# A hybrid RWKV, retention and feed-forward layer for prompt and samples

A Trainium2 kernel in Tile, and a series of changes to it. Each change is traced through the code, then its result is given.

`main` walks the weight stream in the order of `steps()`: each 512-column block is loaded by DMA, rounded by ScalarE into `hi`, and its remainder is written by VectorE into `lo`. Every step issues three matmuls, hi by xh, hi by xl and lo by xh, into one PSUM bank, and the finished bank, or an SBUF copy of it, goes to the job's `post` generator. The input operand of all projections except down, which reads `acts`, lives in `self.xh` and `self.xl`, first filled by `convert`, then by `prep` for the out jobs and by `hn` for the gate and up jobs. `Plan` interleaves the generators with `main`; a draft `Step` records the decisions and buffer lifetimes, and the final `Step` replays them with scratch tiles placed in two arenas. The framework derives the semaphores from the accesses in program order, and `need`, `ready` and `self.done` fix that order where Python must wait.

## The inputs

The reference program's inputs, by name, type and shape:

~~~text
x_prompt: float32 [1, 256, 2048]
x_sample: float32 [8, 4, 2048]
state_shift: float32 [1, 8, 3360]
state_rwkv: float32 [1, 8, 16, 64, 64]
state_ret: float32 [1, 8, 4, 256, 256]
meta_tokens: float32 [16, 2048]
norm_mix: float32 [1, 2048]
w_in: float32 [1, 2048, 7456]
rwkv_mu: float32 [1, 3360]
rwkv_w0: float32 [1, 1024]
rwkv_w2: float32 [1, 64, 1024]
rwkv_a0: float32 [1, 1024]
rwkv_a2: float32 [1, 64, 1024]
rwkv_g2: float32 [1, 160, 1024]
rwkv_kk: float32 [1, 1024]
rwkv_ka: float32 [1, 1024]
rwkv_rk: float32 [1, 16, 64]
rwkv_ln_w: float32 [1, 1024]
rwkv_ln_b: float32 [1, 1024]
w_out: float32 [1, 2048, 2048]
norm_ffn: float32 [1, 2048]
w_gate: float32 [1, 2048, 5632]
w_up: float32 [1, 2048, 5632]
w_down: float32 [1, 5632, 2048]
norm_final: float32 [2048]
~~~

## The kernel

This version passes the check below. Parts that the changes do not touch are left out, as marked.

~~~python
import math
import numpy as np
import concourse.bass as bass
import concourse.tile as tile
from concourse import mybir
F32 = mybir.dt.float32
F32R = mybir.dt.float32r
I32 = mybir.dt.int32
AF = mybir.ActivationFunctionType
ALU = mybir.AluOpType
AX = mybir.AxisListType
P = 128
D = 2048
KT = D // P
SEQ = 256
META = 16
NB = 8
NS = 4
T = META + SEQ + NB * NS
XW = T + 16
TO = SEQ + NB * NS
NP = META + SEQ
TP = NP + NB * (NS + 1)
RW = 1024
RCOLS = 3 * RW + 64 + 64 + 160
NPAIR = 8
RH = 4
RD = 256
FF = 5632
FT = FF // P
FSTEP = 4
PAST = 2048
RMS_EPS = 1e-6
GN_EPS = 64e-5
EXPH = math.exp(-0.5)
UB = [0, 16, 80, 144, 208]
NU = 5
ACC = 2
LATE = 20000
WARM = 10
BRIDGE = 4
WR = 5
WCOLS = 512
WS = 5
PAIRS = 2
PMAX = 3
AHEAD = 2
RETS = 2
RAHEAD = 3
RSTART = (3, 5, 6, 6)
ORDER = "p0 p1 g0 p2 r0 p3 p4 g1 p5 r1 p6 g2 p7 g3 r2 r3"
PV = {}
_o = 0
for _n, _w in [("mul", 3), ("muk", 8), ("mur", 8), ("muv", 8), ("w0", 8), ("a0", 8), ("kk", 8), ("ka", 8),
               ("rk", 8), ("lnw", 8), ("lnb", 8), ("gmix", 16), ("gffn", 16), ("gfin", 16)]:
    PV[_n] = _o
    _o += _w
NPV = _o
CV = {}
_o = 0
for _n, _w in [("id", 128), ("blk", 128), ("mar", 256), ("lvl", 2 * 64), ("m16", 64), ("i16", 16), ("h16", 32), ("h32", 128), ("rst", TP),
               ("bm128", 8), ("ks", 12), ("kss", 4), ("qs", 128), ("own", 256), ("sel", 32)]:
    CV[_n] = _o
    _o += _w
NCV = _o
LASTK = T - P
KEYS = ((0, META, SEQ, 0), (P, P, NP - P, SEQ), (LASTK, 2 * P, T - 2 * P, SEQ + NP - P))
RMW = SEQ + NP - P + T - 2 * P
ROOM = 33040
GAP = 56
WIDE = 4200
FREE, GAPS, TRIES = 800.0, (2000.0, 1000.0, 500.0, 200.0, 50.0, 0.0), 12
def zcols():
    lora = 3 * RW
    tiles = [np.arange(lora, lora + 128), np.arange(lora + 128, lora + 256), np.arange(lora + 256, lora + 288)]
    for p in range(NPAIR):
        for base in (RW, 0, 2 * RW):
            tiles.append(base + p * P + np.arange(P))
    ev, od = np.arange(0, RD, 2), np.arange(1, RD, 2)
    for h in range(RH):
        for g in (0, 1):
            b = RCOLS + g * RW + h * RD
            tiles += [b + ev, b + od]
        b = RCOLS + 2 * RW + h * RD
# ... lines 85 to 89 left out
def sequence():
    seq = [("in", i) for i in range(3)]
    for what in ORDER.split():
        h = int(what[1])
        at, n = {"p": (3 + 3 * h, 3), "r": (27 + 6 * h, 6), "g": (51 + 2 * h, 2)}[what[0]]
        seq += [("in", at + i) for i in range(n)]
    seq += [("out", half, m) for half in range(2) for m in range(KT)]
    gu = lambda f: [("gate", f), ("up", f)]
    seq += sum([gu(f) for f in range(FSTEP)], [])
    for f0 in range(0, FT, FSTEP):
        f1 = min(f0 + FSTEP, FT)
        nxt = range(f1, min(f1 + FSTEP, FT))
        seq += sum([gu(f) for f in nxt[:1]], []) + [("down", f0, m) for m in range(KT)]
        seq += sum([gu(f) for f in nxt[1:]], [])
    return seq
def steps():
    seq = sequence()
    first = []
    for k in range(KT):
        first += [(key, k) for key in seq[:2]]
        if k % 4 == 3:
            first += [(seq[2], i) for i in range(k - 3, k + 1)]
    return first + [(key, k) for key in seq[3:] for k in range(extent(key)[0])]
def extent(key):
    if key[0] == "down":
        return min(FSTEP, FT - key[1]), P
    return 8 if key[0] == "out" else KT, 32 if key == ("in", 2) else P
def constants():
    f = np.float32
# ... lines 119 to 127 left out
    for n in (16, 32):
        lv.append(((s // (2 * n) == t // (2 * n)) & ((s // n) % 2 == 0) & ((t // n) % 2 == 1)).astype(f))
    put("lvl", np.concatenate(lv, 1))
    q = np.arange(64)[None, :]
# ... lines 132 to 140 left out
    put("rst", np.tile(rst, (P, 1)))
# ... lines 142 to 150 left out
    for h in range(RH):
        pw = lambda d: np.where(d >= 0, np.exp((lg[h] * np.maximum(d, 0).astype(f)).astype(f)), 0).astype(f)
        for i, (k0, q0, n, o) in enumerate(KEYS):
            last = i == 2
            ks[:, h, i] = np.where(new if last else True, pw(NP - 1 - k0 - r) / 16, 0)
            n = n - 32 if last else n
            m = pw(q0 + np.arange(n)[None, :] - k0 - r[:, None]) / 16
            rm[h, :, o:o + n] = np.where(new[:, None], m, 0) if last else m
        rm[h, P - 32:, RMW - 32:] = np.where(bb[:, None] == bb[None, :], pw(tt[None, :] - tt[:, None]) / 16, 0)
        kss[P - 32:, h] = pw(3 - tt) / 16
# ... lines 161 to 163 left out
    put("qs", np.tile(qs.reshape(1, 128), (P, 1)))
    put("own", np.tile((np.arange(8)[:, None] == bb[None, :]).astype(f).reshape(1, 256), (P, 1)))
    put("sel", (r[:, None] % 32 == np.arange(32)[None, :]).astype(f))
    pos = np.concatenate([np.arange(NP), np.tile(PAST + np.arange(NS), NB)]).astype(f)
    lin = np.append(np.arange(RD // 2 - 1, dtype=f) * f(1 / (RD // 2 - 1)), f(1.0)).astype(f)
    inv = (f(1.0) / (f(10000.0) ** lin)).astype(f)
    ang = (inv[:, None] * pos[None, :]).astype(f).astype(np.float64)
# ... lines 171 to 173 left out
def pack(x_prompt, x_sample, state_shift, state_rwkv, state_ret, meta_tokens, norm_mix, w_in,
# ... lines 175 to 215 left out
    lw[:, 0], lw[:, 1] = np.tile(a(rwkv_w2)[0], (2, 1)), np.tile(a(rwkv_a2)[0], (2, 1))
    lw[:, 2], lw[:96, 3] = a(rwkv_g2)[0][:P], np.tile(a(rwkv_g2)[0][P:], (3, 1))
# ... lines 218 to 232 left out
OUTS = {"y": (P, KT, TO), "sh": (P, 27, 9), "rwp": (NPAIR, P, 64), "rws": (NPAIR, P, NB, 64),
# ... lines 234 to 246 left out
    def undo(r):
        z = np.zeros(r.shape[:-3] + (RD, RD), f)
        z[..., 0::2, :] = r[..., 0, :, :]
        z[..., 1::2, :] = r[..., 1, :, :]
        return z
# ... lines 252 to 258 left out
    def __init__(self, plan, eng, name):
        self._plan, self._eng, self._name = plan, eng, name
    def __getattr__(self, what):
        f = getattr(self._eng, what)
        def call(*a, **k):
            self._plan.book(self._name, what, a, k)
            return self._plan.keep(f(*a, **k))
        return call
class Plan:
# ... lines 268 to 282 left out
    def decide(self, f):
        if not self.draft:
            return self.log.pop(0)
        self.log.append(f())
        return self.log[-1]
    def follows(self, name, old):
        uses = self.uses.get(old, [])
        if uses:
            _, done, by, _ = max(uses, key=lambda u: u[1])
            self.uses[name] = [((0, P, 0, 1 << 30), done, by, True)]
    @staticmethod
    def box(x):
        (pitch, rows), *free = x.ap
        p, f = divmod(x.offset, pitch)
        return p, p + rows, f, f + 1 + sum((n - 1) * abs(s) for s, n in free)
# ... lines 298 to 367 left out
    def array(self, what, out, w, x, ready):
# ... lines 369 to 382 left out
        self.idle += max(0.0, ready - at)
        if ready > at + 20 and w.dtype != F32R:
            dur += 90
        at = max(at, ready)
# ... lines 387 to 390 left out
    def add(self, gen, rank, ready=None):
        self.made += 1
        self.streams.append([rank, self.made, self.clock["PE"] if ready is None else ready, gen])
        self.streams.sort(key=lambda s: s[:2])
    def pick(self, over):
        now = self.clock["PE"]
        s = next((s for s in self.streams if s[2] <= now), None)
        if s is None and over:
            assert self.streams, "nothing left to wait for"
            s = min(self.streams, key=lambda s: s[2])
        return s[1] if s else 0
    def step(self, s):
        self.end = s[2]
        try:
            next(s[3])
            s[2] = self.end if self.end > s[2] else max(s[2], self.clock["PE"]) + 300
        except StopIteration:
            self.streams.remove(s)
    def run(self, main):
        over = blocked = False
        while self.streams or not over:
            number = self.decide(lambda: self.pick(over or blocked))
            blocked = False
            if number:
                self.step(next(s for s in self.streams if s[1] == number))
                continue
            try:
                blocked = not next(main)
            except StopIteration:
                over = True
class Room:
    def __init__(self):
        self.spans, self.index, self.places, self.size, self.taken = [], {}, None, 0, 0
    def note(self, ap, size):
        self.index[ap.name] = len(self.spans)
        self.spans.append([size, None, 0, 0.0, 0.0])
    def use(self, x, count, at, done):
        i = self.index.get(getattr(x, "name", None))
        if i is None:
            return
        span = self.spans[i]
        if span[1] is None:
            span[1], span[3] = count, at
        span[2], span[4] = count, max(span[4], done)
    def place(self, limit):
        best = None
        for gap in GAPS:
            for key in (lambda n, a, b, *_: (-n, a), lambda n, a, b, *_: (-n * (b - a), a), lambda n, a, b, *_: (a - b, -n),
                        lambda n, a, b, *_: (-n // 256, a - b), lambda n, a, b, *_: (-n // 512, a)):
                order = sorted((i for i, span in enumerate(self.spans) if span[1] is not None), key=lambda i: key(*self.spans[i]))
                for _ in range(TRIES):
                    found = self.pack(order, limit, gap)
# ... lines 443 to 451 left out
    def pack(self, order, limit, gap):
        done, places, lack, end = [], [0] * len(self.spans), 0.0, 0
        for i in order:
            size, a, b, at, until = self.spans[i]
            size = -(-size // 8) * 8
            near = []
            for o, n, c, d, s, u in done:
                if a <= d and c <= b:
                    near.append((o, o + n, -1.0))
                else:
                    free = max(0.0, at - u if d < a else s - until)
                    if free < 2000.0:
                        near.append((o, o + n, free))
            near.sort()
            best = None
            for o in sorted({0, *(e for _, e, _ in near)}):
                if o + size > limit:
                    break
                free = min((f for s, e, f in near if s < o + size and o < e), default=2000.0)
                if free > -1.0 and (best is None or free > best[0]):
                    best = free, o
                    if free >= gap:
# ... lines 474 to 477 left out
            places[i] = best[1]
            end = max(end, best[1] + size)
            done.append((best[1], size, a, b, at, until))
        return lack, end, places
    def take(self, size):
        i = self.taken
        assert self.spans[i][0] == size
        self.taken += 1
        return self.places[i]
class Job:
    def __init__(self, key, xs, post, cols=(0, T), need=None, ready=None, prep=None):
        self.key, self.xs, self.post, self.cols = key, xs, post, cols
        self.need, self.ready, self.prep = need, ready, prep
class Step:
    def __init__(self, tc, I, O, ctx, rooms, draft, log):
        self.tc, self.nc, self.I, self.O = tc, tc.nc, I, O
        self.rooms, self.draft = rooms, draft
        pool = lambda n, b, **k: ctx.enter_context(tc.tile_pool(name=n, bufs=b, **k))
        self.cp = pool("const", 1)
        self.wp = pool("weights", 1)
        self.mp = pool("scratch", 1)
        self.ap_ = pool("acc", ACC, space=bass.MemoryType.PSUM)
        self.pp = pool("psum", 8 - ACC, space=bass.MemoryType.PSUM)
        self.n, self.tags = 0, {}
        self.plan = pl = Plan(self.nc, rooms, draft, log, (lambda i: i) if draft else tc.keep_in_program_order)
        self.sp = pl.sp
        if not draft:
            self.arena = {dt: self.mp.tile([P, r.size + (GAP if dt == F32 else 0)], dt, tag=f"arena_{dt}", name=f"arena_{dt}")
                          for dt, r in rooms.items()}
        self.pe, self.dve, self.act, self.pool = pl.pe, pl.dve, pl.act, pl.pool
        pl.outside = {v.name for v in (*I.values(), *O.values())}
        self.outs = []
        self.live = 0
        self.done = set()
    def put(self, dst, src):
        self.outs.append((self.plan.clock["PE"] + LATE, dst, src))
    def flush(self, all=False):
        due = lambda: sum(all or at <= self.plan.clock["PE"] for at, _, _ in self.outs)
        for _ in range(self.plan.decide(due)):
            _, dst, src = self.outs.pop(0)
            self.sp.dma_start(dst, src)
    def t(self, shape, tag, dt=F32, bufs=None, pool=None):
        self.n += 1
        if pool is not None:
            ap = pool.tile(shape, dt, tag=tag, name=f"{tag}_{self.n}", **({} if bufs is None else {"bufs": bufs}))
            if tag in ("mm", "acc"):
                self.plan.banks.add(ap.name)
            old = self.tags.setdefault(tag, [])
            old.append(ap.name)
            n = {"mm": 8 - ACC, "acc": ACC}.get(tag, bufs)
            if n and len(old) > n:
                self.plan.follows(ap.name, old[-1 - n])
            return ap
        size = math.prod(shape[1:])
        if self.draft:
            ap = self.mp.tile(shape, dt, tag=f"t{self.n}", name=f"{tag}_{self.n}")
            self.rooms[dt].note(ap, size)
            return ap
        o = self.rooms[dt].take(size)
        flat = self.arena[dt][:shape[0], o:o + size]
        if len(shape) > 2:
            names = "abcde"[:len(shape) - 1]
            flat = flat.rearrange(f"p ({' '.join(names)}) -> p {' '.join(names)}", **dict(zip(names, shape[1:])))
        return flat
    def ps(self):
        return self.t([P, 512], "mm", pool=self.pp)
    def pv(self, name, i=0):
        c = PV[name] + i
        return self.pvt[:, c:c + 1]
    def cv(self, name, w, p0=0, p1=P):
        return self.cst[p0:p1, CV[name]:CV[name] + w]
    def load(self, part=1):
        n = WCOLS // part
        i, o = divmod(self.loaded, WCOLS)
        if o == 0:
            self.raws.append(self.t([P, WCOLS], "wr", pool=self.wp, bufs=WR))
        self.sp.dma_start(self.raws[-1][:, o:o + n], self.I["big"][i, :, o:o + n])
        self.loaded += n
    def cast(self, parts=1):
        hi = self.t([P, 512], "wh", F32R, pool=self.wp, bufs=WS)
        lo = self.t([P, 512], "wl", F32R, pool=self.wp, bufs=WS)
        o = self.halved % WCOLS
        raw = self.raws[0][:, o:o + 512]
        n = 512 // parts
        part = [slice(c * n, (c + 1) * n) for c in range(parts)]
        for c in part:
            self.act.copy(hi[:, c], raw[:, c])
        self.halves.append((hi, lo))
        self.rests.append((lo, [(lo[:, c], raw[:, c], hi[:, c]) for c in part]))
        self.halved += 512
        if o + 512 == WCOLS:
            self.raws.pop(0)
    def rest(self):
        for _, parts in self.rests:
            for r in parts:
                self.dve.tensor_sub(*r)
        self.rests = []
    def main(self, jobs):
        total = self.I["big"].shape[0] * WCOLS
        at = 0
        accs = {}
        for key, k in steps():
            j = jobs[key]
            K, m = extent(key)
            n = j.cols[1] - j.cols[0]
            if k == 0:
                while self.live == ACC or j.need is not None and not j.need():
                    yield False
                self.flush()
                if j.prep is not None:
                    j.prep()
                if at:
                    accs[key] = self.t([P, 512], "acc", pool=self.ap_)
                    self.live += 1
                else:
                    accs[key] = self.first = self.ps()
            acc = accs[key]
            o = at % 512
            if o == 0:
                starting = self.converted < KT
                self.convert(k + 1)
                while self.loaded < min(total, at + WR * WCOLS):
                    self.load()
                while self.halved < min(total, at + (1 if starting else WS - 1) * 512):
                    self.cast(1 if at > 512 else 2)
                hi, lo = self.halves.pop(0)
                if self.rests and self.rests[0][0] is lo:
                    self.rest()
            if o == 256:
                self.rest()
            self.convert(k + 3)
            xh, xl = (v[:, j.cols[0]:j.cols[1]] for v in j.xs[k])
            self.pe.matmul(acc[:m, :n], hi[:, o:o + m], xh, start=k == 0, stop=False)
            self.pe.matmul(acc[:m, :n], hi[:, o:o + m], xl, start=False, stop=False)
            self.pe.matmul(acc[:m, :n], lo[:, o:o + m], xh, start=False, stop=k == K - 1)
            at += m
            if k == K - 1:
                del accs[key]
                self.plan.add(self.evacuate(j, acc), 0, self.plan.clock["PE"] + 250)
            yield True
    def evacuate(self, j, acc):
        if j.ready is not None and j.ready not in self.done:
            n = j.cols[1] - j.cols[0]
            m = extent(j.key)[1]
            raw = self.t([P, n], "raw")
            self.act.copy(raw[:m], acc[:m, :n])
            self.live -= acc is not self.first
            yield
            while j.ready not in self.done:
                yield
            yield from j.post(raw)
            return
        post = j.post(acc)
        more = next(post, self) is not self
        self.live -= acc is not self.first
        if more:
            yield
            yield from post
    def hn(self, m):
        hm, gm = self.ht[m // 4][:, m % 4, :], self.pv("gffn", m)
        self.act.activation(self.xh[:, m, :TO], hm, AF.Copy, scale=gm)
        self.dve.scalar_tensor_tensor(self.xl[:, m, :TO], hm, gm, self.xh[:, m, :TO], op0=ALU.mult, op1=ALU.subtract)
    def rsqrt(self, src, scale, eps, floor=None, out=None):
        dve, act = self.dve, self.act
        m, n = src.shape
        x = self.t([m, n], "rsx")
        y = out if out is not None else self.t([m, n], "rsy")
        a = self.t([m, n], "rsa")
        wide = n > 64
        if floor is not None:
            dve.tensor_scalar(x, src, floor, None, op0=ALU.max)
        elif wide:
            act.activation(x, src, AF.Identity, scale=scale, bias=self.eps[eps][:m])
            yield
        else:
            dve.tensor_scalar(x, src, scale, eps, op0=ALU.mult, op1=ALU.add)
        dve.tensor_scalar(a.bitcast(I32), x.bitcast(I32), 1, None, op0=ALU.logical_shift_right)
        yield
        dve.tensor_scalar(y.bitcast(I32), a.bitcast(I32), -1, 0x5F1FFFF9, op0=ALU.mult, op1=ALU.add)
        for c, d in (0.703952253, 2.38924456), (0.5, 3.0):
            if wide:
                yield
                act.activation(a, y, AF.Square)
                yield
                dve.scalar_tensor_tensor(a, a, -c, x, op0=ALU.mult, op1=ALU.mult)
            else:
                dve.tensor_mul(a, x, y)
                yield
                dve.scalar_tensor_tensor(a, a, -c, y, op0=ALU.mult, op1=ALU.mult)
            dve.scalar_tensor_tensor(y, a, c * d, y, op0=ALU.add, op1=ALU.mult)
        yield
        return y
    def start(self):
        I = self.I
        self.pvt = self.t([P, NPV], "pv", pool=self.cp)
        self.ones = self.t([P, P], "ones", pool=self.cp)
        self.dve.memset(self.ones, 1.0)
        self.omu = self.t([P, 46], "omu", pool=self.cp)
        self.eps = {}
        for c, e in enumerate((RMS_EPS, GN_EPS, 4 * RMS_EPS), 27):
            self.eps[e] = self.omu[:, c:c + 1]
            self.pool.memset(self.eps[e], e)
        xh, xl = self.xh, self.xl
        warm = self.t([P, 1], "warm")
        self.act.activation(warm, self.ones[:, :1], AF.Tanh)
        gx = self.t([P, KT + KT * T], "xr")
        self.gx = gx[:, :KT]
        xr = self.xr = gx[:, KT:].rearrange("p (k t) -> p k t", t=T)
        x = lambda a, b: self.sp.dma_start(xr[:, a:b], xT(I)[:, a:b, :])
        self.sp.dma_start(gx[:, :KT + T], I["xT"][:, :KT + T])
        self.load(2)
        x(1, 2)
# ... lines 690 to 694 left out
        self.load(2)
        for k in range(4, KT, 2):
            self.load()
            x(k, k + 2)
# ... lines 699 to 702 left out
    def convert(self, n):
        xh, xl, xr = self.xh, self.xl, self.xr
        for k in range(self.converted, min(n, KT)):
            gm = self.gx[:, k:k + 1]
            self.act.activation(xh[:, k, :], xr[:, k, :], AF.Copy, scale=gm)
            self.dve.scalar_tensor_tensor(xl[:, k, :], xr[:, k, :], gm, xh[:, k, :], op0=ALU.mult, op1=ALU.subtract)
            self.converted += 1
            if self.converted == KT:
                self.plan.add(self.constants(), 0)
    def constants(self):
# ... lines 713 to 716 left out
        self.sp.dma_start(self.shin, I["shift"])
        self.cst = self.t([P, NCV], "cst", pool=self.cp)
        self.sp.dma_start(self.cst, I["cst"])
        for g in range(0, KT, 4):
            self.act.activation(xr[:, g:g + 4], xr[:, g:g + 4], AF.Square)
            if g % 8:
# ... lines 723 to 733 left out
        self.dve.tensor_mul(self.csr, self.csr, self.rstd1[:, None, :].to_broadcast([P, 2, T]))
        self.shout = self.t([P, 27, 9], "shout", pool=self.cp)
        self.pool.memset(self.shout, 0.0)
        self.half = self.t([P, 4, 8], "half", pool=self.cp)
        for i, n in enumerate(("w0", "a0", "ka")):
            self.dve.tensor_scalar(self.half[:, i, :], self.pvt[:, PV[n]:PV[n] + 8], 0.5, None, op0=ALU.mult)
        self.dve.tensor_scalar(self.half[:, 3, :], self.pvt[:, PV["ka"]:PV["ka"] + 8], -0.5, 1.0,
                               op0=ALU.mult, op1=ALU.add)
        self.dve.tensor_scalar(self.omu[:, :27], self.pvt[:, :27], -1.0, 1.0, op0=ALU.mult, op1=ALU.add)
        self.done.add("const")
    def mixed(self, acc, i, tag, mu, m=P, c0=0):
# ... lines 745 to 765 left out
        return o
    def z_job(self, i, post, need=None, c0=0):
        return Job(("in", i), self.xs, post, cols=(c0, T), need=need, ready="const")
    def lora_post(self, i):
        act, dve = self.act, self.dve
        def post(acc):
            if i == 0:
                x = yield from self.mixed(acc, 0, "wa", ("mul", 0))
                act.activation(x[:64], x[:64], AF.Tanh)
                yield
                w, a = self.xw = self.t([P, TP], "xw", F32R), self.t([P, TP], "xa", F32R)
                act.copy(w[:64], x[:64])
                act.copy(a[64:], x[64:])
                yield
                dve.tensor_sub(w[64:], x[:64], w[:64])
                dve.tensor_sub(a[:64], x[64:], a[64:])
                self.done.add(("lora", i))
                return
            m = P if i == 1 else 32
            g = yield from self.mixed(acc, i, f"gm{i}", ("mul", i), m, META - 2)
            x = self.t([P, TO], f"gd{i}")
            act.activation(x[:m, :SEQ], g[:m, META:NP], AF.Tanh, scale=0.5)
            act.activation(four(x[:m, SEQ:]), smp(g[:m]), AF.Tanh, scale=0.5)
            yield
            dve.tensor_scalar(x[:m], x[:m], 0.5, 0.5, op0=ALU.mult, op1=ALU.add)
            yield
            if i == 1:
                hl = self.xg = self.t([P, 2, TO], "xg", F32R)
                act.copy(hl[:, 0, :], x)
                yield
                dve.tensor_sub(hl[:, 1, :], x, hl[:, 0, :])
            else:
                hl = self.xg3 = self.t([P, TO], "xg3", F32R)
                act.copy(hl[:32], x[:32])
                act.copy(hl[64:96], x[:32])
                yield
                dve.tensor_sub(hl[32:64], x[:32], hl[:32])
            self.done.add(("lora", i))
        return post
    def lora_weights(self, p, half, z):
        act, dve = self.act, self.dve
        lw = self.t([P, 2, P], "lw")
# ... lines 808 to 818 left out
    def pair_jobs(self, p):
        z = {}
        def post(name, i):
            def f(acc):
                if name == "k":
                    self.plan.add(self.lora_weights(p, 0, z), 0)
                z[name] = yield from self.mixed(acc, i, "z" + name, ("mu" + name, p), c0=META - 2 if name == "r" else 0)
                if name == "v":
                    self.plan.add(self.pair(p, z), 1 + p)
            return f
# ... lines 829 to 973 left out
    def bonus(self, bon, r, kf, v, rkb):
        rkc = self.t([P, TO], "rkc")
        self.dve.tensor_mul(rkc[:, :SEQ], r[:, META:NP], kf[:, META:NP])
        self.dve.tensor_mul(four(rkc[:, SEQ:]), smp(r), smp(kf))
        yield
        pq = self.ps()
        self.pe.matmul(pq[:, :TO], rkb, rkc, start=True, stop=True)
        yield
        self.dve.tensor_mul(bon[:, :SEQ], pq[:, :SEQ], v[:, META:NP])
        self.dve.tensor_mul(four(bon[:, SEQ:]), four(pq[:, SEQ:TO]), smp(v))
# ... lines 984 to 1053 left out
        def spread(c):
            dve.tensor_mul(tn.rearrange("p u h (q c) -> p u (h q) c", c=32), c[:, :, None, :].to_broadcast([P, n, 4, 32]),
                           h32[:, None, :, :].to_broadcast([P, n, 4, 32]))
# ... lines 1057 to 1145 left out
        def part(a, q, s):
            o0, n = parts[q, s]
            return a[:, o0:o0 + n].rearrange("p (b k i) -> p b k i", b=NB, k=2)
        def each(a, s):
            return a[:, :, s:s + 1][:, :, :, None].to_broadcast([P, NB, 2, 4 - s])
# ... lines 1151 to 1251 left out
        def v_post(e):
            def f(acc):
                if e == 0:
                    r[2] = self.t([P, 2, T], "rv")
                dve.tensor_mul(r[2][:, e, :], acc[:, :T], self.rstd1)
                yield
                if e:
                    self.plan.add(self.ret(h, r[0], r[1], r[2]), 20 + h)
            return f
# ... lines 1261 to 1277 left out
        def states():
            for _ in range(2):
                s0 = self.t([P, 2, 2, RD], "s0r")
                self.sp.dma_start(s0, self.I["s0r"][h, len(s0s)])
                s0s.append(s0)
# ... lines 1283 to 1395 left out
    def gate_jobs(self, h):
        def post(e):
            def f(acc):
                g = self.t([P, TO], "gate")
                self.dve.tensor_mul(g, acc[:, :TO], self.rstd1[:, META:T])
                yield
                t = self.t([P, TO], "gtan")
                self.act.activation(t, g, AF.Tanh, scale=0.5)
                yield
                self.dve.scalar_tensor_tensor(t, t, 1.0, g, op0=ALU.add, op1=ALU.mult)
                self.gates[h, e] = t
                yield
                if e:
                    yield from self.ret_out(h)
            return f
        return [Job(("in", 51 + 2 * h + e), self.xs, post(e), cols=(META, T)) for e in range(2)]
    def ret_out(self, h):
        if h not in self.on or (h, 1) not in self.gates:
            return
        on = self.on.pop(h)
        for e in range(2):
            t = self.gates[h, e]
            self.dve.tensor_mul(t, t, on[:, e, :])
            self.os[8 + 2 * h + e] = t
            self.done.add(("o", 8 + 2 * h + e))
            yield
    def sumsq(self, ssq, src, first):
        if first:
            self.act.activation(ssq, src, AF.Square)
        else:
            sq = self.t([P, TO], "sq2")
            self.act.activation(sq, src, AF.Square)
            yield
            self.dve.tensor_add(ssq, ssq, sq)
    def rstd_from(self, ssq, more=None):
        ps = self.ps()
        n = TO // 3
        for c in range(3):
            self.pe.matmul(ps[:n, c:c + 1], ssq[:, c * n:(c + 1) * n], self.ones[:, :1], start=True, stop=more is None)
            if more is not None:
                self.pe.matmul(ps[:n, c:c + 1], more[:, c * n:(c + 1) * n], self.ones[:, :1], start=False, stop=True)
        if more is None:
            yield
            rs = yield from self.rsqrt(ps[:n, :3], 1.0 / D, RMS_EPS)
        else:
            self.bridge(1)
            yield
            rs = self.t([n, 3], "rsz")
            self.act.activation(rs, ps[:n, :3], AF.Sqrt, scale=1.0 / D, bias=self.eps[RMS_EPS][:n])
            yield
            self.dve.reciprocal(rs, rs)
# ... lines 1447 to 1453 left out
    def bridge(self, n=BRIDGE):
        pt = self.ps()
        for _ in range(n):
            self.pe.matmul(pt[:, :P], self.ones, self.ones, start=True, stop=True)
    def out_jobs(self, half):
        dve, act = self.dve, self.act
        def post(m):
            def f(acc):
                if half == 0 and m % 4 == 0 and m < 12:
                    residual(m + 4)
                if half and m == 0:
                    self.ssq2 = self.t([P, TO], "ssq2")
                hm = self.ht[m // 4][:, m % 4, :]
                dve.tensor_add(hm, hm, acc[:, :TO])
                if not half:
                    return
                yield
                if m < 8:
                    self.hn(m)
                if m == KT - 1:
                    for i in range(8, KT):
                        self.hn(i)
                    self.done.add("hs")
                yield from self.sumsq(self.ssq2, hm, m == 0)
                if m == KT - 1:
                    yield
                    rstd = yield from self.rstd_from(self.ssq2)
                    self.rstd2 = self.t([P, TO], "rstd")
                    act.copy(self.rstd2, rstd)
                    self.done.add("rstd2")
            return f
        ks = range(8 * half, 8 * half + 8)
        def residual(m):
            ht = self.t([P, 4, TO], "ht")
            self.sp.dma_start(ht, xT(self.I)[:, m:m + 4, META:])
            self.ht.append(ht)
        def prep():
            if half == 0:
                residual(0)
            for k in ks:
                act.copy(self.xh[:, k, :TO], self.os[k])
                dve.tensor_sub(self.xl[:, k, :TO], self.os[k], self.xh[:, k, :TO])
        need = lambda: all(("o", k) in self.done for k in ks)
        return [Job(("out", half, m), self.xs[8 * half:], post(m), cols=(0, TO),
                    need=None if m else need, prep=None if m else prep) for m in range(KT)]
    def ffn_jobs(self):
        dve, act = self.dve, self.act
        hold = {}
        def gu_post(f, f0, up, acts, last):
            def g(acc):
                t = self.t([P, TO], "fu" if up else "fg")
                dve.tensor_mul(t, acc[:, :TO], self.rstd2)
                yield
                if not up:
                    act.activation(t, t, AF.Silu)
                    hold[f] = t
                    return
                while f not in hold:
                    yield
                dve.tensor_mul(t, t, hold.pop(f))
                yield
                hl = self.t([P, 2, XW], "act", F32R)[:, :, :TO]
                act.copy(hl[:, 0, :], t)
                yield
                dve.tensor_sub(hl[:, 1, :], t, hl[:, 0, :])
                acts[f - f0] = hl[:, 0, :], hl[:, 1, :]
                if last:
                    self.done.add(("act", f))
            return g
        def down_post(m, fin):
            def g(acc):
                hm = self.ht[m // 4][:, m % 4, :]
                if fin and m == KT - 1:
                    sq = self.t([P, TO], "sq2")
                    third = [slice(c * TO // 3, (c + 1) * TO // 3) for c in range(3)]
                    for c in third:
                        dve.tensor_add(hm[:, c], hm[:, c], acc[:, c])
                    for c in third:
                        act.activation(sq[:, c], hm[:, c], AF.Square)
                    self.bridge()
                    yield
                    yield from self.final(sq)
                    return
                dve.tensor_add(hm, hm, acc[:, :TO])
                if fin:
                    if m == 0:
                        self.ssq3 = self.t([P, TO], "ssq3")
                        root = self.t([P, 1], "root")
                        act.activation(root, self.ones[:, :1], AF.Sqrt)
                    yield
                    yield from self.sumsq(self.ssq3, hm, m == 0)
                    yield
                    act.activation(hm, hm, AF.Copy, scale=self.pv("gfin", m))
            return g
        jobs = []
        for f0 in range(0, FT, FSTEP):
            f1 = min(f0 + FSTEP, FT)
            acts = {}
            for f in range(f0, f1):
                for up, name in enumerate(("gate", "up")):
                    jobs.append(Job((name, f), self.xs, gu_post(f, f0, up, acts, f == f1 - 1), cols=(0, TO),
                                    need=lambda: "hs" in self.done, ready="rstd2"))
            for m in range(KT):
                jobs.append(Job(("down", f0, m), acts, down_post(m, f1 == FT), cols=(0, TO),
                                need=lambda f=f1 - 1: ("act", f) in self.done))
        return jobs
    def final(self, sq):
        rstd = yield from self.rstd_from(self.ssq3, sq)
        hm = self.ht[-1][:, 3, :]
        self.act.activation(hm, hm, AF.Copy, scale=self.pv("gfin", KT - 1))
        for m, n in [(0, 1), (1, 1)] + [(m, 2) for m in range(2, KT, 2)]:
            h = self.ht[m // 4][:, m % 4:m % 4 + n, :]
            self.dve.tensor_mul(h, h, rstd[:, None, :].to_broadcast([P, n, TO]))
            self.sp.dma_start(self.O["y"][:, m:m + n, :], h)
    def build(self, gam4):
        self.gam4 = gam4
        self.shifts = 0
        self.os, self.on, self.gates, self.ht, self.xs_of = [None] * KT, {}, {}, [], {}
        self.xh = self.t([P, KT, XW], "xh", F32R, pool=self.cp)[:, :, :T]
        self.xl = self.t([P, KT, XW], "xl", F32R, pool=self.cp)[:, :, :T]
        self.xs = [(self.xh[:, k, :], self.xl[:, k, :]) for k in range(KT)]
        jobs = [self.z_job(i, self.lora_post(i), c0=META - 2 if i else 0) for i in range(3)]
        for h in range(NPAIR):
            jobs += self.pair_jobs(h)
        for h in range(RH):
            jobs += self.ret_jobs(h) + self.gate_jobs(h)
        jobs += self.out_jobs(0) + self.out_jobs(1) + self.ffn_jobs()
        jobs = {j.key: j for j in jobs}
        self.raws, self.halves, self.rests, self.loaded, self.halved = [], [], [], 0, 0
        self.start()
        self.plan.run(self.main(jobs))
        self.flush(all=True)
HALF = (slice(0, 64), slice(64, P))
def xT(I):
    return I["xT"][:, KT:].rearrange("p (k t) -> p k t", t=T)
def smp(a):
    return a[:, NP:TP].rearrange("p (b c) -> p b c", c=5)[:, :, 1:]
def two(a, u):
    return a[:, u:u + 2].rearrange("p u c -> p (u c)")
def flat(a, u):
    return a[:, u].rearrange("p h c -> p (h c)")
def four(a):
    return a.rearrange("p (b c) -> p b c", c=4)
def body(tc, I, O):
    from contextlib import ExitStack
    gam4 = constants()[3]
    rooms = {F32: Room(), F32R: Room()}
    nc = draft(I, O)
    log = []
    Step(tile.TileContext(nc[0]).__enter__(), nc[1], nc[2], ExitStack(), rooms, True, log).build(gam4)
    rooms[F32R].place(WIDE)
    rooms[F32].place(ROOM - rooms[F32R].size)
    with ExitStack() as ctx:
        Step(tc, I, O, ctx, rooms, False, log).build(gam4)
def draft(I, O):
    import concourse.bacc as _bacc
    nc = _bacc.Bacc("TRN2", target_bir_lowering=False, num_devices=1)
    new = lambda d, kind: {k: nc.dram_tensor(k + "_draft", v.shape, F32, kind=kind).ap() for k, v in d.items()}
    return nc, new(I, "ExternalInput"), new(O, "ExternalOutput")
def kernel(**inputs):
    import concourse.bacc as _bacc
    from concourse.bass_utils import run_bass_kernel_spmd as _run
    arrays = pack(**inputs)
    nc = _bacc.Bacc("TRN2", target_bir_lowering=False, num_devices=1)
    I = {k: nc.dram_tensor(k, v.shape, mybir.dt.from_np(v.dtype), kind="ExternalInput").ap() for k, v in arrays.items()}
    O = {k: nc.dram_tensor("out_" + k, s, F32, kind="ExternalOutput").ap() for k, s in OUTS.items()}
    with tile.TileContext(nc) as tc:
        body(tc, I, O)
    r = _run(nc, [arrays], core_ids=[0])
    return unpack({k: r.results[0]["out_" + k] for k in OUTS})
~~~

## The check

Each version is built for the chip and then run in the instruction-level simulator with its race detector on. The run must end, and the outputs must be finite and agree with the reference within bounds. A version can fail by a data race (a PSUM bank conflict among them), a semaphore race, a deadlock, NaN or inf, wrong values, a read of memory that it has not written, or a refusal by the build. The simulator fills memory that was never written with NaN and refuses most reads of bytes that still belong to an earlier tile. Tile gives a tile its slot at its first write; tiles of one tag take their slots in the order in which the code first writes them, while other ready work may be reordered; a deadlock over slots is found when the kernel is built.

## Change 1, to the kernel above

~~~diff
--- before.py
+++ after.py
@@ -63,6 +63,8 @@
     CV[_n] = _o
     _o += _w
 NCV = _o
+SHIFT_X = [20] * KT
+SHIFT_A = [20] * 11
 LASTK = T - P
 KEYS = ((0, META, SEQ, 0), (P, P, NP - P, SEQ), (LASTK, 2 * P, T - 2 * P, SEQ + NP - P))
 RMW = SEQ + NP - P + T - 2 * P
@@ -493,6 +495,7 @@
         self.tc, self.nc, self.I, self.O = tc, tc.nc, I, O
         self.rooms, self.draft = rooms, draft
         pool = lambda n, b, **k: ctx.enter_context(tc.tile_pool(name=n, bufs=b, **k))
+        self.lp = pool("lows", 1)
         self.cp = pool("const", 1)
         self.wp = pool("weights", 1)
         self.mp = pool("scratch", 1)
@@ -555,7 +558,7 @@
         self.loaded += n
     def cast(self, parts=1):
         hi = self.t([P, 512], "wh", F32R, pool=self.wp, bufs=WS)
-        lo = self.t([P, 512], "wl", F32R, pool=self.wp, bufs=WS)
+        lo = self.t([P, 512], "wl", F32R, pool=self.lp, bufs=WS)
         o = self.halved % WCOLS
         raw = self.raws[0][:, o:o + 512]
         n = 512 // parts
@@ -635,8 +638,9 @@
             yield from post
     def hn(self, m):
         hm, gm = self.ht[m // 4][:, m % 4, :], self.pv("gffn", m)
-        self.act.activation(self.xh[:, m, :TO], hm, AF.Copy, scale=gm)
-        self.dve.scalar_tensor_tensor(self.xl[:, m, :TO], hm, gm, self.xh[:, m, :TO], op0=ALU.mult, op1=ALU.subtract)
+        xh, xl = self.xf[m]
+        self.act.activation(xh, hm, AF.Copy, scale=gm)
+        self.dve.scalar_tensor_tensor(xl, hm, gm, xh, op0=ALU.mult, op1=ALU.subtract)
     def rsqrt(self, src, scale, eps, floor=None, out=None):
         dve, act = self.dve, self.act
         m, n = src.shape
@@ -1491,10 +1495,11 @@
             if half == 0:
                 residual(0)
             for k in ks:
-                act.copy(self.xh[:, k, :TO], self.os[k])
-                dve.tensor_sub(self.xl[:, k, :TO], self.os[k], self.xh[:, k, :TO])
+                xh, xl = self.xf[k]
+                act.copy(xh, self.os[k])
+                dve.tensor_sub(xl, self.os[k], xh)
         need = lambda: all(("o", k) in self.done for k in ks)
-        return [Job(("out", half, m), self.xs[8 * half:], post(m), cols=(0, TO),
+        return [Job(("out", half, m), self.xf[8 * half:], post(m), cols=(0, TO),
                     need=None if m else need, prep=None if m else prep) for m in range(KT)]
     def ffn_jobs(self):
         dve, act = self.dve, self.act
@@ -1512,7 +1517,8 @@
                     yield
                 dve.tensor_mul(t, t, hold.pop(f))
                 yield
-                hl = self.t([P, 2, XW], "act", F32R)[:, :, :TO]
+                s = SHIFT_A[f0 // FSTEP]
+                hl = self.t([P, 2, XW], "act", F32R)[:, :, s:s + TO]
                 act.copy(hl[:, 0, :], t)
                 yield
                 dve.tensor_sub(hl[:, 1, :], t, hl[:, 0, :])
@@ -1551,7 +1557,7 @@
             acts = {}
             for f in range(f0, f1):
                 for up, name in enumerate(("gate", "up")):
-                    jobs.append(Job((name, f), self.xs, gu_post(f, f0, up, acts, f == f1 - 1), cols=(0, TO),
+                    jobs.append(Job((name, f), self.xf, gu_post(f, f0, up, acts, f == f1 - 1), cols=(0, TO),
                                     need=lambda: "hs" in self.done, ready="rstd2"))
             for m in range(KT):
                 jobs.append(Job(("down", f0, m), acts, down_post(m, f1 == FT), cols=(0, TO),
@@ -1569,8 +1575,10 @@
         self.gam4 = gam4
         self.shifts = 0
         self.os, self.on, self.gates, self.ht, self.xs_of = [None] * KT, {}, {}, [], {}
-        self.xh = self.t([P, KT, XW], "xh", F32R, pool=self.cp)[:, :, :T]
-        self.xl = self.t([P, KT, XW], "xl", F32R, pool=self.cp)[:, :, :T]
+        xh = self.t([P, KT, XW], "xh", F32R, pool=self.cp)
+        xl = self.t([P, KT, XW], "xl", F32R, pool=self.cp)
+        self.xh, self.xl = xh[:, :, :T], xl[:, :, :T]
+        self.xf = [(xh[:, k, s:s + TO], xl[:, k, s:s + TO]) for k, s in enumerate(SHIFT_X)]
         self.xs = [(self.xh[:, k, :], self.xl[:, k, :]) for k in range(KT)]
         jobs = [self.z_job(i, self.lora_post(i), c0=META - 2 if i else 0) for i in range(3)]
         for h in range(NPAIR):
~~~

The change moves the `wl` tiles to a new pool `lows` and lets the out, gate and up jobs and the `act` tiles use column windows shifted by `SHIFT_X` and `SHIFT_A`. Two things are to be checked: whether every reader of `self.xf` and `acts` takes exactly the columns its writer filled, inside `XW`, and whether `lo` in `lows` keeps the slot order that `cast` and `rest` rely on.

`XW` is 320 and `TO` is 288, so a shift of 20 gives columns 20 to 307 of each slice. `prep` writes both members of `self.xf[k]` for `range(8 * half, 8 * half + 8)`, and the out job takes `self.xf[8 * half:]` with `cols=(0, TO)` and eight steps. `hn` writes `self.xf[m]` for 0 to 15, and gate and up read the same sixteen views. `f0 // FSTEP` runs from 0 to 10, inside the eleven entries of `SHIFT_A`, and `acts` stores the halves of the very `hl` that was filled. Each reader therefore takes exactly its writer's columns.

`lo` keeps the tag `wl` and `bufs=WS`, five slots. Its first write is the `tensor_sub` in `rest`, which follows `self.rests`, filled in cast order. In block b, `main` casts up to `at + 4 * 512`, that is blocks b to b+3. The tile of b+3 takes the slot of b-2, whose matmuls were issued earlier. No `lo` waits for a later matmul.

Verdict: it passes the check.

Result: the version passed the check.

## Change 2, to the kernel above

~~~diff
--- before.py
+++ after.py
@@ -607,9 +607,18 @@
                 self.rest()
             self.convert(k + 3)
             xh, xl = (v[:, j.cols[0]:j.cols[1]] for v in j.xs[k])
-            self.pe.matmul(acc[:m, :n], hi[:, o:o + m], xh, start=k == 0, stop=False)
-            self.pe.matmul(acc[:m, :n], hi[:, o:o + m], xl, start=False, stop=False)
-            self.pe.matmul(acc[:m, :n], lo[:, o:o + m], xh, start=False, stop=k == K - 1)
+            hx, hy, ly = ((hi, xh), (hi, xl), (lo, xh))
+            three = (hx, hy, ly)
+            to = [acc]
+            if key[0] in ("gate", "up"):
+                three = ((hx, hy, ly), (hx, ly, hy), (ly, hx, hy), (hy, hx, ly))[key[1] % 4]
+            elif key[0] == "down" and key[1] // FSTEP % 2:
+                if k == 0:
+                    self.second[key] = self.ps()
+                to = [acc, self.second[key]]
+            last = [3 * K - len(to) + i for i in range(len(to))]
+            for i, (w, x) in enumerate(three, 3 * k):
+                self.pe.matmul(to[i % len(to)][:m, :n], w[:, o:o + m], x, start=i < len(to), stop=i in last)
             at += m
             if k == K - 1:
                 del accs[key]
@@ -1520,7 +1529,7 @@
                 if last:
                     self.done.add(("act", f))
             return g
-        def down_post(m, fin):
+        def down_post(m, fin, f0):
             def g(acc):
                 hm = self.ht[m // 4][:, m % 4, :]
                 if fin and m == KT - 1:
@@ -1535,6 +1544,8 @@
                     yield from self.final(sq)
                     return
                 dve.tensor_add(hm, hm, acc[:, :TO])
+                if ("down", f0, m) in self.second:
+                    dve.tensor_add(hm, hm, self.second.pop(("down", f0, m))[:, :TO])
                 if fin:
                     if m == 0:
                         self.ssq3 = self.t([P, TO], "ssq3")
@@ -1554,7 +1565,7 @@
                     jobs.append(Job((name, f), self.xs, gu_post(f, f0, up, acts, f == f1 - 1), cols=(0, TO),
                                     need=lambda: "hs" in self.done, ready="rstd2"))
             for m in range(KT):
-                jobs.append(Job(("down", f0, m), acts, down_post(m, f1 == FT), cols=(0, TO),
+                jobs.append(Job(("down", f0, m), acts, down_post(m, f1 == FT, f0), cols=(0, TO),
                                 need=lambda f=f1 - 1: ("act", f) in self.done))
         return jobs
     def final(self, sq):
@@ -1571,6 +1582,7 @@
         self.os, self.on, self.gates, self.ht, self.xs_of = [None] * KT, {}, {}, [], {}
         self.xh = self.t([P, KT, XW], "xh", F32R, pool=self.cp)[:, :, :T]
         self.xl = self.t([P, KT, XW], "xl", F32R, pool=self.cp)[:, :, :T]
+        self.second = {}
         self.xs = [(self.xh[:, k, :], self.xl[:, k, :]) for k in range(KT)]
         jobs = [self.z_job(i, self.lora_post(i), c0=META - 2 if i else 0) for i in range(3)]
         for h in range(NPAIR):
~~~

The change varies the order of the three matmuls in gate and up jobs, and splits odd down groups between `acc` and a bank in `self.second`, which `down_post` adds. Two things are to be checked: whether each bank gets exactly one `start`, one `stop` and a read of its whole sum, and whether `lo` and the `mm` slots are ready and released in the order the matmuls need.

For gate and up, `K` is 16 and i runs from 0 to 47; `start` holds at i = 0, `last` is [47], and each permutation has `hx`, `hy` and `ly` once. In an odd down group `K` is 4 and i runs to 11: even i go to `acc`, odd i to the second bank, with starts at 0 and 1 and stops at 10 and 11. Each `[P, 512]` tile is a bank of its own, and the Trainium skill's page "PSUM — Partial Sum Buffer" limits a start's clearing to its bank. `down_post` adds 288 columns of both. Its early return needs `f0` = 40, group 10, which is even and has no second bank.

With `ly` first, `lo` is still issued by `rest` at `o == 256` of an earlier block or at its own `o == 0`, before the matmul. `mm` has six slots. A down job starts only with `self.live` below 2, and `live` falls after both adds are issued. At most two second banks are open, and the read that frees one is issued before a third is taken.

Verdict: it passes the check.

Result: the version passed the check.

## Change 3, on top of change 1

~~~diff
--- before.py
+++ after.py
@@ -638,9 +638,8 @@
             yield from post
     def hn(self, m):
         hm, gm = self.ht[m // 4][:, m % 4, :], self.pv("gffn", m)
-        xh, xl = self.xf[m]
-        self.act.activation(xh, hm, AF.Copy, scale=gm)
-        self.dve.scalar_tensor_tensor(xl, hm, gm, xh, op0=ALU.mult, op1=ALU.subtract)
+        self.act.activation(self.xh[:, m, :TO], hm, AF.Copy, scale=gm)
+        self.dve.scalar_tensor_tensor(self.xl[:, m, :TO], hm, gm, self.xh[:, m, :TO], op0=ALU.mult, op1=ALU.subtract)
     def rsqrt(self, src, scale, eps, floor=None, out=None):
         dve, act = self.dve, self.act
         m, n = src.shape
~~~

The change makes `hn` write its results to columns zero to `TO` of `self.xh` and `self.xl` instead of the `self.xf` views. Two things are to be checked: whether the `hn` writes stay ordered after the out matmuls that read overlapping columns, and whether the gate and up jobs read, column for column, what `hn` wrote.

`hn(m)` for m below 8 runs in posts of half 1, after all half 0 matmuls on slices 0 to 7 are issued; `hn(8)` to `hn(15)` run in the post of the last out job. The out matmuls read columns 20 to 307 and `hn` writes 0 to 287, so the overlap 20 to 287 is a dependence in program order. The writes stay behind the reads.

`hn` now puts token c at column c of `self.xh[:, m]`. Gate and up still take `self.xf`, built as `xh[:, k, s:s + TO]` with s = 20, so their column c is column 20 + c of the tile. For c from 0 to 267 that is token c + 20. For c from 268 to 287 it is columns 288 to 307, beyond what `hn` writes, where `prep` had left columns 268 to 287 of `self.os[k]`.

The gate result is scaled by column c of `self.rstd2` and the down sum is added to column c of `hm`. Every token's residual thus receives a feed-forward result that is not its own, which is finite but wrong.

Verdict: it gives wrong values.

Result: the version gave wrong values.

~~~text
output 0 (1, 256, 2048): relative error 5.267e-01 (under 2e-2 is asked for); farthest at (0, 199, 693): -0.027983825653791428 for -2.5402917861938477
output 1 (8, 4, 2048): relative error 7.161e-01 (under 2e-2 is asked for); farthest at (5, 2, 1817): 0.6237698197364807 for -2.874612331390381
output 2 (1, 1, 3360): relative error 4.520e-07 (under 2e-2 is asked for); farthest at (0, 0, 1893): -1.7539070844650269 for -1.753904938697815
output 3 (1, 1, 16, 64, 64): relative error 4.444e-06 (under 2e-2 is asked for); farthest at (0, 0, 5, 11, 52): -5.158194541931152 for -5.158273220062256
output 4 (1, 1, 4, 256, 256): relative error 3.450e-06 (under 2e-2 is asked for); farthest at (0, 0, 3, 3, 29): -0.06714069843292236 for -0.06708839535713196
[cut]
~~~

## Change 4, on top of change 1

~~~diff
--- before.py
+++ after.py
@@ -1557,7 +1557,7 @@
             acts = {}
             for f in range(f0, f1):
                 for up, name in enumerate(("gate", "up")):
-                    jobs.append(Job((name, f), self.xf, gu_post(f, f0, up, acts, f == f1 - 1), cols=(0, TO),
+                    jobs.append(Job((name, f), self.xs, gu_post(f, f0, up, acts, f == f1 - 1), cols=(0, TO),
                                     need=lambda: "hs" in self.done, ready="rstd2"))
             for m in range(KT):
                 jobs.append(Job(("down", f0, m), acts, down_post(m, f1 == FT), cols=(0, TO),
~~~

The change makes the gate and up jobs take their moving operands from `self.xs` instead of `self.xf`, with `cols=(0, TO)` kept. Two things are to be checked: whether the columns those jobs read are the ones `hn` fills, token for token, and whether the `need` on `"hs"` places every `hn` write before the first gate matmul in program order.

`hn` writes `self.xf[m]`, which is `xh[:, k, s:s + TO]` with s = 20, so token c of the 288 lands in column 20 + c of the tile. The gate and up jobs now take `self.xs[k]`, which begins at column 0, and `cols=(0, TO)` gives columns 0 to 287. For c from 20 to 287 the job's column c is therefore token c - 20. Columns 0 to 19 lie outside the window of `hn` and of `prep`; `convert` filled them with the scaled layer input. Tokens 268 to 287, in columns 288 to 307, are not read at all.

`self.done.add("hs")` follows the loop over `hn(8)` to `hn(15)` with no yield between, and the calls for m below 8 stand in posts of earlier out jobs, older streams of the same rank. `need` holds the first gate step until then, so the order is right.

The matmul waits for the proper writes and reads shifted columns. The down sum is added to `hm` at column c, so every token receives a feed-forward result that is not its own.

Verdict: it gives wrong values.

Result: the version gave wrong values.

~~~text
output 0 (1, 256, 2048): relative error 5.172e-01 (under 2e-2 is asked for); farthest at (0, 85, 1214): -0.8683622479438782 for 1.7448705434799194
output 1 (8, 4, 2048): relative error 5.312e-01 (under 2e-2 is asked for); farthest at (2, 0, 368): 1.127250075340271 for -1.4699227809906006
output 2 (1, 1, 3360): relative error 4.520e-07 (under 2e-2 is asked for); farthest at (0, 0, 1893): -1.7539070844650269 for -1.753904938697815
output 3 (1, 1, 16, 64, 64): relative error 4.444e-06 (under 2e-2 is asked for); farthest at (0, 0, 5, 11, 52): -5.158194541931152 for -5.158273220062256
output 4 (1, 1, 4, 256, 256): relative error 3.450e-06 (under 2e-2 is asked for); farthest at (0, 0, 3, 3, 29): -0.06714069843292236 for -0.06708839535713196
[cut]
~~~
